# A change to a kernel

A Trainium2 kernel in raw Bass. Each change is traced through the code before it is run; then its result is given, and at the end why.

## The inputs

From the reference program:

~~~python
D_MODEL = 1024
BATCH = 1
SEQ = 128
DEPTH = 1
DEC_BATCH = 1
DEC_SEQ = 128
PAST_LEN = 128
GRID_W = 64
N_HEADS = 8
HEAD_K = D_MODEL // N_HEADS
HEAD_V = D_MODEL // N_HEADS
HGRN_K = N_HEADS * HEAD_K
HGRN_V = N_HEADS * HEAD_V
CHUNK = 16
CONV_DIM = D_MODEL // 2
CONV_WIDTH = 31
N_EXPERTS = 64
N_GROUPS = 8
TOPK_GROUPS = 4
TOP_K = 8
EXPERT_FF = 256
SHARED_FF = 256
ROUTED_SCALE = 2.5
N_MOD = 6
EPS = 1e-6
IN_COLS = 3 * HGRN_K + 2 * HGRN_V + 2 * CONV_DIM + 2 * D_MODEL
kernel_name = 'hybrid_hgrn2_conformer_moe_prefix_diffusion'
_drawn_inputs = setup_inputs
def setup_inputs(seed: int = 0) -> dict:
    key = jax.random.key(seed)
    ks = jax.random.split(key, 32)
    def nrm(k, shape, scale):
        return jax.random.normal(k, shape, jnp.float32) * scale
    d = D_MODEL
    return {
        'x_prompt': nrm(ks[0], (BATCH, SEQ, d), 1.0),
        'x_sample': nrm(ks[1], (DEC_BATCH, DEC_SEQ, d), 1.0),
        'state_hgrn': nrm(ks[2], (DEC_BATCH, DEPTH, 2, N_HEADS, HEAD_K, HEAD_V), 0.3),
        'c': nrm(ks[3], (DEC_BATCH, d), 1.0),
        'c_ctx': nrm(ks[4], (d,), 1.0),
        'w_ada': nrm(ks[5], (DEPTH, d, N_MOD * d), 0.5 * d ** -0.5),
        'b_ada': nrm(ks[6], (DEPTH, N_MOD * d), 0.02),
        'norm1_g': 1.0 + nrm(ks[7], (DEPTH, d), 0.02),
        'w_in': nrm(ks[8], (DEPTH, d, IN_COLS), d ** -0.5),
        'hgrn_lb_logits': nrm(ks[9], (DEPTH, 2, HGRN_K), 0.5),
        'hgrn_norm_g': 1.0 + nrm(ks[10], (DEPTH, HGRN_V), 0.02),
        'w_proj_hgrn': nrm(ks[11], (DEPTH, HGRN_V, d), HGRN_V ** -0.5),
        'conv_dw_w': nrm(ks[12], (DEPTH, CONV_WIDTH, CONV_DIM), CONV_WIDTH ** -0.5),
        'conv_dw_b': nrm(ks[13], (DEPTH, CONV_DIM), 0.02),
        'conv_norm_g': 1.0 + nrm(ks[14], (DEPTH, CONV_DIM), 0.02),
        'conv_norm_b': nrm(ks[15], (DEPTH, CONV_DIM), 0.02),
        'w_proj_conv': nrm(ks[16], (DEPTH, CONV_DIM, d), CONV_DIM ** -0.5),
        'w_out': nrm(ks[17], (DEPTH, d, d), d ** -0.5),
        'norm2_g': 1.0 + nrm(ks[18], (DEPTH, d), 0.02),
        'w_router': nrm(ks[19], (DEPTH, d, N_EXPERTS), d ** -0.5),
        'router_bias': nrm(ks[20], (DEPTH, N_EXPERTS), 0.01),
        'w_expert_gate_up': nrm(ks[21], (DEPTH, N_EXPERTS, d, 2 * EXPERT_FF), d ** -0.5),
        'w_expert_down': nrm(ks[22], (DEPTH, N_EXPERTS, EXPERT_FF, d), EXPERT_FF ** -0.5),
        'w_shared_gate_up': nrm(ks[23], (DEPTH, d, 2 * SHARED_FF), d ** -0.5),
        'w_shared_down': nrm(ks[24], (DEPTH, SHARED_FF, d), SHARED_FF ** -0.5),
        'final_norm_g': 1.0 + nrm(ks[25], (d,), 0.02),
    }
def setup_inputs(seed=0):
    import zlib
    import numpy as np
    out = dict(_drawn_inputs(seed))
    spreads = {}
    factors = {'state_hgrn': 8.0,
     'norm1_g': 2.875,
     'hgrn_norm_g': 6.231,
     'conv_dw_b': 19.177,
     'conv_norm_g': 29.614,
     'conv_norm_b': 37.912,
     'final_norm_g': 7.965,
     'norm2_g': 4.464,
     'router_bias': 3.184}
    for name, (base, spread) in spreads.items():
        noise = np.random.default_rng([zlib.crc32(name.encode()), seed]).standard_normal(out[name].shape)
        drawn = base * np.exp(spread * noise) if base else spread * noise
        out[name] = jnp.asarray(drawn.astype(out[name].dtype))
    for name, factor in factors.items():
        out[name] = (out[name] * factor).astype(out[name].dtype)
    return out
~~~

## The kernel

This version passes the check below. Parts that the changes do not touch are left out, as marked.

~~~python
from contextlib import ExitStack
import concourse.bass as bass
from concourse import mybir
from concourse.alu_op_type import AluOpType as ALU
ACT = mybir.ActivationFunctionType
F32 = mybir.dt.float32
F32R = mybir.dt.float32r
I32 = mybir.dt.int32
U32 = mybir.dt.uint32
AX = mybir.AxisListType.X
P = 128
D = 1024
KD = D // P
NS = 2
T = NS * P
H = 8
NE = 64
FF = 256
TOPK = 8
ROUTED_SCALE = 2.5
EPS = 1e-6
# ... lines 22 to 25 left out
C = 64
LEVELS = 7
NX = T * TOPK // C
NI = NE + NX
ITERS = NI // 4
MAIN = NE // 4
BIG = 3.0e38
USE_IF = True
C_ID, C_MASK = 0, P
C_TRI = C_MASK + LEVELS * P
C_TRIE = C_TRI + P
C_IOTA = C_TRIE + NE
# ... lines 38 to 40 left out
C_ALL = C_SUM + NS
# ... lines 42 to 45 left out
M_SH1, M_SC1, M_GT1, M_SH2, M_SC2, M_GT2 = 0, 8, 16, 24, 32, 40
# ... lines 47 to 50 left out
        self.eng, self.sem, self.n = eng, sem, 0
    def mark(self, instruction):
        instruction.then_inc(self.sem, 1)
        self.n += 1
        return self.n
    def wait(self, n=None):
        self.eng.wait_ge(self.sem, self.n if n is None else n)
    def step(self, instruction):
        self.mark(instruction)
        self.wait()
def build(nc, A, outs):
    y_prompt, y_sample, new_state = outs
    ctx = ExitStack()
    with ctx:
        def at(name, kb, shape, dt=F32):
            return nc.alloc_sbuf_tensor_at(name, shape, dt, offset=BASE + int(kb * KB))
        def sem(name):
            return ctx.enter_context(nc.semaphore(name))
# ... lines 69 to 73 left out
        x_t = at("x_t", 96, [P, KD, T])
        h_t = at("h_t", 104, [P, KD, T])
# ... lines 76 to 85 left out
        tmp = at("tmp", 185, [P, 2, 512])
        consts = at("consts", 189, [P, C_ALL])
        vec = at("vec", 194.5, [P, P])
        small = at("small", 195, [P, 256])
        ones = at("ones", 196, [P, P])
# ... lines 91 to 99 left out
        w_gu = [at(f"w_gu{i}", 24 * i, [P, KD, 2 * FF]) for i in range(4)]
        w_dn = [at(f"w_dn{i}", 24 * i + 16, [P, 2, D]) for i in range(4)]
# ... lines 102 to 108 stand in the diff
        sel_t = [at(f"sel_t{i}", 154 + i, [P, T], F32R) for i in range(2)]
        act_t = at("act_t", 156, [P, 2, P])
        act_r = at("act_r", 157, [P, 2 * P])
        sil = at("sil", 158, [P, 2 * P])
        y_hi = [at(f"y_hi{i}", 160 + 2 * i, [P, 512], F32R) for i in range(2)]
        y_lo = [at(f"y_lo{i}", 164 + 2 * i, [P, 512], F32R) for i in range(2)]
        fin_g = at("fin_g", 168, [P, D])
        pos_i = at("pos_i", 172, [P, NS, NI + 4])
        comb_i = at("comb_i", 173, [P, NS, NI + 4])
        comb_p = [at(f"comb_p{i}", 174 + i / 32, [P, NS, 2]) for i in range(2)]
        w_slot = [at(f"w_slot{i}", 174.125 + i / 32, [P, 1]) for i in range(2)]
        e_row = at("e_row", 174.5, [P, NX + 4], I32)
# ... lines 121 to 128 stand in the diff
        bank = [pb(f"bank{i}") for i in range(8)]
        y_acc = [[bank[4 + 2 * s + h] for h in range(2)] for s in range(NS)]
        ident = consts[:, C_ID:C_ID + P]
        def sm(lo, n):
            return small[:, lo:lo + n]
        csil = sm(0, 16)
        gain1 = sm(16, 16)
        gain2 = sm(32, 16)
# ... lines 137 to 141 left out
        ssq_c = sm(100, 2)
        rms_c = sm(102, 2)
# ... lines 144 to 151 stand in the diff
        mod_v = mod[:, :, :]
        s_x, s_cst, s_rows, s_s0, s_wr, s_fing = map(sem, ("x_loaded", "consts_loaded", "rows_loaded", "s0_loaded", "router_loaded", "fing_loaded"))
        s_w = [sem(f"ring_loaded{i}") for i in range(4)]
        s_gu = [sem(f"gu_loaded{i}") for i in range(4)]
        s_dn = [sem(f"dn_loaded{i}") for i in range(4)]
        s_init = sem("init_done")
        own_dve, own_act, own_pool = sem("own_dve"), sem("own_act"), sem("own_pool")
# ... lines 159 to 165 left out
        proj_ready = sem("proj_ready")
        act_evac, dve_evac = sem("act_evac"), sem("dve_evac")
# ... lines 168 to 171 left out
        conv_done, mean_ready, cen_done, csq_done = map(sem, ("conv_done", "mean_ready", "centred", "conv_squared"))
        cvar_ready, cms_done, crms_done, cdiag_done = map(sem, ("cvar_ready", "cms_done", "crms_done", "cdiag_done"))
        cb_ready, cn_done, cs_done, cact_done = map(sem, ("conv_bcast_ready", "conv_normed", "conv_sig", "conv_act"))
        o_ready, o_copied, osq_ready = sem("o_ready"), sem("o_copied"), sem("o_ssq_ready")
        oms_done, orms_done = sem("o_ms_done"), sem("o_rms_done")
# ... lines 177 to 197 stand in the diff
        blocks = [(f"ada{j}", cols(w_ada, 512 * j)) for j in range(4)]
        ada_after = {name: 4 + n for n, name in enumerate(("u1", "u2", "q0", "zf0", "zb0", "q1", "zf1", "zb1"))}
# ... lines 200 to 214 left out
        gu_src = A["w_expert_gate_up"][0].rearrange("e (p k) f -> e p k f", k=KD)
        dn_src = A["w_expert_down"][0].rearrange("e (c p) d -> e p c d", p=P)
        fills, n_act, n_dve = [], 0, 0
        for name, n, by in ([(f"xt{j}", 1, "act") for j in range(4)] + [(f"h{j}", 1, "dve") for j in range(4)]
                            + [("u1", 2, "act"), ("u2", 2, "act"), ("q0", 2, "act"), ("zf0", 2, "act"), ("zb0", 2, "act"),
# ... lines 220 to 226 stand in the diff
                    fills.append((name, j, act_evac, n_act))
                else:
# ... lines 229 to 231 left out
        def fill_bank(name, j=0):
            return bank[fill_no[name, j] % 4]
# ... lines 234 to 239 left out
        def evacuated(eng, name, j=0):
            eng.wait_ge(fills[fill_no[name, j]][2], fills[fill_no[name, j]][3])
        def filled(eng, name, j=0):
            eng.wait_ge(proj_ready, fill_no[name, j] + 1)
# ... lines 244 to 266 left out
        selm = r(NS * NE).rearrange("p (s e) -> p s e", s=NS)
# ... lines 268 to 270 left out
        comb = r(NS * NE).rearrange("p (s e) -> p s e", s=NS)
        wsum = r(2)
        wrec = r(2)
        posm = r(NS * NE).rearrange("p (s e) -> p s e", s=NS)
# ... lines 275 to 279 left out
        neg = r(P)
# ... lines 281 to 307 left out
        def _(sp):
# ... lines 309 to 311 left out
            for s, name in enumerate(("x_prompt", "x_sample")):
                sp.dma_start(x_tok[:, s, :], A[name][0]).then_inc(s_x, 16)
            for n, (name, src) in enumerate(blocks):
                if n >= 4:
                    released(sp, blocks[n - 4][0])
                sp.dma_start(tile_of(name), src).then_inc(s_w[n % 4], 16)
                if name == "ph1":
                    released(sp, "pc")
                    sp.dma_start(w_r[:, :, :], A["w_router"][0].rearrange("(k p) e -> p k e", p=P)).then_inc(s_wr, 16)
                if name == "v0":
# ... lines 322 to 327 stand in the diff
                    sp.dma_start(w_sg[:, :, :], cols(A["w_shared_gate_up"][0], 0)).then_inc(s_sg, 16)
                    sp.dma_start(fin_g[:, :], A["final_norm_g"].rearrange("(a d) -> a d", a=1).broadcast_to([P, D])).then_inc(s_fing, 16)
            def load(slot, e):
                sp.dma_start(w_gu[slot][:, :, :], gu_src[e]).then_inc(s_gu[slot], 16)
                sp.dma_start(w_dn[slot][:, :, :], dn_src[e]).then_inc(s_dn[slot], 16)
            last = {i: max(n for n in range(len(blocks)) if n % 4 == i) for i in range(4)}
            for slot, over in ((1, (1, 2)), (0, (0, 1)), (2, (3,)), (3, ())):
                for i in over:
                    released(sp, blocks[last[i]][0])
                if slot == 2:
                    released(sp, "wo1")
# ... lines 339 to 364 stand in the diff
            sp.wait_ge(s_state, 16)
            sp.wait_ge(s_out, 32)
        @block.gpsimd
        def _(pool):
            own = Own(pool, own_pool)
            def rsqrt(out, in_, n):
                return nc.gpsimd.tensor_tensor(out, in_, mhalf[:, 0:n], ALU.pow)
# ... lines 372 to 392 left out
            for level in range(LEVELS):
# ... lines 394 to 404 left out
                nc.gpsimd.tensor_tensor(kf[:, :, 0, :], kf[:, :, 0, :], tf[:, :, 1, 0:1].broadcast_to([P, nb, m]), ALU.mult).then_inc(k_done, 1)
                nc.gpsimd.tensor_tensor(kb[:, :, 1, :], kb[:, :, 1, :], tb[:, :, 0, 0:1].broadcast_to([P, nb, m]), ALU.mult).then_inc(k_done, 1)
# ... lines 407 to 416 stand in the diff
            for x, dst in loads_small[1::2]:
                act.dma_start(dst, x).then_inc(s_rows, 16)
            act.wait_ge(s_x, 32)
            for s in range(NS):
                junk = tmp[:, :, :].rearrange("p a n -> p (a n)")
                if s:
                    own.wait()
# ... lines 424 to 529 left out
            o_and_squares(3)
# ... lines 531 to 568 stand in the diff
                    act.wait_ge(dn_ready, p * 2 + (h + 1))
                    nc.scalar.activation(y_hi[h][:, :], bank[(3 - b, 2 + b)[h]][:, :], ACT.Copy).then_inc(hi_ready, 1)
# ... lines 571 to 579 stand in the diff
            V = nc.vector
# ... lines 581 to 733 left out
            for j in range(4):
# ... lines 735 to 738 left out
                V.tensor_tensor(dd, dd, gb[:, 2 * j:2 * j + 2, :].rearrange("p h t -> p (h t)"), ALU.add).then_inc(merged, 1)
            for j in range(4):
                key = (f"wo{j // 2}", j % 2)
                filled(dve, *key)
                for kk in range(2):
                    for s in range(NS):
                        k = 2 * j + kk
# ... lines 746 to 778 stand in the diff
                    own.mark(V.max(top[:, s, g, :], sel[:, s, 8 * g:8 * g + 8]))
            own.wait()
# ... lines 781 to 809 left out
            V.tensor_tensor(nxt[0:NE, 3:4], nxt[0:NE, 0:1], nxt[0:NE, 2:3], ALU.add).then_inc(nx_done, 1)
# ... lines 811 to 814 left out
            own.mark(V.tensor_scalar(hot[0:NE, :], iota_x, endx[0:NE, 0:1], None, ALU.is_ge))
            own.mark(V.tensor_scalar(hot2[0:NE, :], iota_x, endx[0:NE, 1:2], None, ALU.is_ge))
# ... lines 817 to 852 stand in the diff
                V.tensor_copy(w_slot[b][0:C, :], bank[0][0:C, T:T + 1])
                V.tensor_copy(w_slot[b][C:P, :], bank[0][C:P, T + 1:T + 2]).then_inc(pt_evac, 1)
# ... lines 855 to 894 stand in the diff
            mm = nc.tensor.matmul
# ... lines 896 to 898 left out
            def open_fill(name, j=0):
                n = fill_no[name, j]
                if n >= 4:
                    pe.wait_ge(fills[n - 4][2], fills[n - 4][3])
                return bank[n % 4]
# ... lines 904 to 908 left out
            def to_channels(name, src, j):
                b = open_fill(*name)
                for kk in range(2):
                    for s in range(NS):
                        k = 2 * j + kk
                        ins = nc.tensor.transpose(b[:, kk * T + s * P:kk * T + (s + 1) * P], src[:, s, k * P:(k + 1) * P], ident)
                return ins
# ... lines 916 to 1090 left out
            final_states(3)
            project("ph0", o_t, before_k=lambda k: pe.wait_ge(ob_used, k // 2 + 1))
# ... lines 1093 to 1125 stand in the diff
            mm(bank[5][:, NE:2 * NE], tri, mask[:, 1, :], start=True, stop=False)
            mm(bank[5][:, NE:2 * NE], ones[:, :], mask[:, 0, :], start=False, stop=True)
# ... lines 1128 to 1139 stand in the diff
                out = bank[5][:, 320 + s * NX:320 + (s + 1) * NX]
                mm(out, tmp[0:NE, 0, s * P:(s + 1) * P], hot[0:NE, :], start=True, stop=False)
                mm(out, neg[0:NE, :], hotb[0:NE, :], start=False, stop=True)
# ... lines 1143 to 1155 stand in the diff
                    for n, (s, part) in enumerate(((0, h_hi), (0, h_lo), (1, h_hi), (1, h_lo))):
                        ins = mm(bank[half][:, i * P:(i + 1) * P], part[:, s, k, :], sel_p[b][:, s, :], start=(n == 0), stop=(n == 3))
                ins.then_inc(gbk_ready if half else ga_ready, 1)
            def turn(b):
                for s in range(NS):
                    nc.tensor.transpose(bank[0][:, s * P:(s + 1) * P], sel_p[b][:, s, :].bitcast(F32), ident)
# ... lines 1162 to 1190 stand in the diff
                for k in range(KD):
# ... lines 1192 to 1209 stand in the diff
                for h, out in enumerate((other, gu_bank)):
                    for c in range(2):
                        for e in range(2):
# ... lines 1213 to 1220 stand in the diff
            with pe.Fori(0, ITERS) as i:
                iteration[0] = i
# ... lines 1223 to 1225 left out
                            pair(b, i * 2 + b)
                else:
# ... lines 1228 to 1240 stand in the diff
def constants():
    import numpy as np
# ... lines 1243 to 1254 left out
def kernel(**inputs):
# ... lines 1256 to 1260 left out
    for name in INPUTS:
        array = np.ascontiguousarray(inputs[name])
        arrays[f"in_{name}"] = array
        aps[name] = nc.dram_tensor(f"in_{name}", array.shape, mybir.dt.from_np(array.dtype), kind="ExternalInput").ap()
    arrays["in_consts"] = constants()
    aps["consts"] = nc.dram_tensor("in_consts", (P, C_ALL), F32, kind="ExternalInput").ap()
# ... lines 1267 to 1271 left out
~~~

## The check

Each version is built for the chip and then run in the instruction-level simulator with its race detector on. The run must end, and the outputs must be finite and agree with the reference within bounds. A version can fail by a data race, a semaphore race, a deadlock, NaN or inf, wrong values, a read of memory that it has not written, or a refusal by the build. The simulator fills memory that was never written with NaN and refuses most reads of bytes that still belong to an earlier tile.

## Change 1, to the kernel above

~~~diff
--- before.py
+++ after.py
@@ -102,7 +102,6 @@
         h_hi = at("h_hi", 112, [P, NS, KD, P], F32R)
         h_lo = at("h_lo", 120, [P, NS, KD, P], F32R)
         x1 = at("x1", 128, [P, NS, D])
-        xn2 = at("xn2", 136, [P, NS, D])
         g2row = at("g2row", 136, [P, NS, D])
         xg = [at(f"xg{i}", 144 + 4 * i, [P, KD, P]) for i in range(2)]
         sel_p = [at(f"sel_p{i}", 152 + i, [P, NS, P], F32R) for i in range(2)]
@@ -121,8 +120,12 @@
         act_s = at("act_s", 176, [P, 2, T])
         sil_s = at("sil_s", 178, [P, 2, T])
         w_sg = at("w_sg", 80, [P, KD, 2 * FF])
-        w_sd = at("w_sd", 104, [P, 2, D])
+        w_sd = at("w_sd", 160, [P, 2, D])
+        ms2 = at("ms2", 158, [P, T])
+        inv2 = at("inv2", 159, [P, T])
+        h_full = at("h_full", 96, [P, NS, KD, P])
         fin = at("fin", 96, [P, NS, D])
+        fin_sq = at("fin_sq", 112, [P, NS, D])
         rt = at("rt", 197, [P, 2048])
         def pb(name):
             return ctx.enter_context(nc.psum_tensor(name, [P, 512], F32))
@@ -144,8 +147,6 @@
         ssq_o = sm(104, 16)
         rms_o = sm(120, 16)
         mhalf = sm(136, 16)
-        ssq2 = sm(152, 2)
-        rms2 = sm(154, 2)
         ssqf = sm(156, 2)
         rmsf = sm(158, 2)
         nwork = small[0:1, 162:163].bitcast(I32)
@@ -177,21 +178,20 @@
         odiag_done, ob_ready, ob_used = sem("o_diag_done"), sem("o_bcast_ready"), sem("o_normed")
         kt_ready, kt_copied, st_ready, st_copied, s_state = map(sem, ("k_tok_ready", "k_tok_copied", "state_ready", "state_copied", "state_stored"))
         merged = sem("merged")
-        tt_ready, tt_copied = sem("x1_tok_ready"), sem("x1_tok_copied")
-        ssq2_done, rms2_done, xn2_done = sem("ssq2_done"), sem("rms2_done"), sem("xn2_done")
+        x1_sq, ssq2_ready, ms2_done, inv2_done = sem("x1_squared"), sem("ssq2_ready"), sem("ms2_done"), sem("inv2_done")
+        x1n_done, h2_done, shared_done, zeroed = sem("x1_normed"), sem("h2_done"), sem("shared_done"), sem("halves_zeroed")
         lg_ready, lg_sig, lg_mask = sem("logits_ready"), sem("scores_done"), sem("mask_done")
-        hr_ready, hr_hi, hr_done = sem("h2_tok_ready"), sem("h2_hi_done"), sem("h2_tok_done")
+        hr_lo = sem("h2_lo_done")
         s_sg, s_sd = sem("shared_gate_up_loaded"), sem("shared_down_loaded")
         cnt_ready, nx_done, end_ready, oh_done = map(sem, ("count_ready", "nx_done", "end_ready", "onehot_done"))
         posm_done, pt1_ready, pt1_copied = sem("posm_done"), sem("post_ready"), sem("post_copied")
         items_ready, items_done = sem("items_ready"), sem("items_done")
-        gr_ready, gr_done = sem("g2row_ready"), sem("g2row_done")
         built, ga_ready, ga_evac, gbk_ready, gbk_evac = map(sem, ("built", "gather_a", "gather_a_evac", "gather_b", "gather_b_evac"))
         pt_ready, pt_evac = sem("sel_t_ready"), sem("sel_t_evac")
         gu_ready, sil_ready, act_ready = sem("gu_ready"), sem("sil_ready"), sem("act_ready")
         t_ready, t_evac = sem("act_t_ready"), sem("act_t_evac")
         dn_ready, hi_ready, y_ready = sem("dn_ready"), sem("y_hi_ready"), sem("y_split_ready")
-        loop_done, y_done, x2_done, f_ssq, f_rms, out_done, s_out = map(sem, ("loop_done", "y_done", "x2_done", "final_ssq", "final_rms", "out_done", "stored"))
+        loop_done, y_done, x2_done, sqf_done, f_ssq, f_rms, out_done, s_out = map(sem, ("loop_done", "y_done", "x2_done", "x2_squared", "final_ssq", "final_rms", "out_done", "stored"))
         def cols(w, c0):
             return w.rearrange("(k p) c -> p k c", p=P)[:, :, c0:c0 + 512]
         w_ada, w_in = A["w_ada"][0], A["w_in"][0]
@@ -220,7 +220,7 @@
                                ("q1", 2, "act"), ("zf1", 2, "act"), ("zb1", 2, "act"), ("v0", 2, "act"), ("v1", 2, "act"),
                                ("og0", 2, "dve"), ("og1", 2, "dve"), ("ga0", 2, "act"), ("ga1", 2, "act"), ("gb0", 2, "act"),
                                ("gb1", 2, "act"), ("pc", 4, "dve"), ("kt", 4, "act"), ("st", 4, "act"), ("ph0", 2, "dve"), ("ph1", 2, "dve"), ("wo0", 2, "dve"), ("wo1", 2, "dve"),
-                               ("t1", 4, "act"), ("n2", 4, "dve"), ("hr", 4, "dve"), ("sg", 1, "act"), ("su", 1, "dve")]):
+                               ("t1", 4, "act"), ("g2", 4, "act"), ("hr", 4, "act"), ("sg", 1, "act"), ("su", 1, "dve")]):
             for j in range(n):
                 if by == "act":
                     n_act += 1
@@ -322,6 +322,7 @@
                     sp.dma_start(s0[:, :, :], A["state_hgrn"][0, 0].rearrange("a h k v -> k (a h) v")).then_inc(s_s0, 16)
                 if name == "ph1":
                     evacuated(sp, "st", 3)
+                    sp.dma_start(w_sd[:, :, :], A["w_shared_down"][0].rearrange("(k p) c -> p k c", p=P)).then_inc(s_sd, 16)
                     sp.dma_start(new_state[0, 0].rearrange("a h k v -> k (a h) v"), s_new[:, :, :]).then_inc(s_state, 16)
                 if name == "wo1":
                     sp.wait_ge(ob_used, 4)
@@ -339,26 +340,31 @@
                 if slot == 3:
                     sp.wait_ge(proj_ready, fill_no["su", 0] + 1)
                 load(slot, slot)
+            def slots_free(i, b, down):
+                if down:
+                    sp.wait_ge(dn_ready, i * 4 + (2 * b - 2))
+                else:
+                    sp.wait_ge(gu_ready, i * 2 + (b - 1))
             with sp.Fori(1, MAIN) as i:
-                for slot in range(4):
-                    if slot % 2 == 0:
-                        sp.wait_ge(dn_ready, i * 4 - 2 + 2 * (slot // 2))
-                    load(slot, i * 4 + slot)
+                for b in range(2):
+                    slots_free(i, b, False)
+                    for slot in (2 * b, 2 * b + 1):
+                        sp.dma_start(w_gu[slot][:, :, :], gu_src[i * 4 + slot]).then_inc(s_gu[slot], 16)
+                    slots_free(i, b, True)
+                    for slot in (2 * b, 2 * b + 1):
+                        sp.dma_start(w_dn[slot][:, :, :], dn_src[i * 4 + slot]).then_inc(s_dn[slot], 16)
             sp.wait_ge(items_done, 2)
+            n = sp.value_load(nwork, min_val=0, max_val=NI)
             with sp.Fori(MAIN, ITERS) as i:
-                def extra():
-                    for slot in range(4):
-                        e = sp.value_load(e_row[0:1, bass.ds(i * 4 + (slot - NE), 1)], min_val=0, max_val=NE - 1)
-                        if slot % 2 == 0:
-                            sp.wait_ge(dn_ready, i * 4 - 2 + 2 * (slot // 2))
-                        sp.dma_start(w_gu[slot][:, :, :], gu_src[bass.ds(e, 1)].rearrange("a p k f -> (a p) k f")).then_inc(s_gu[slot], 16)
-                        sp.dma_start(w_dn[slot][:, :, :], dn_src[bass.ds(e, 1)].rearrange("a p c d -> (a p) c d")).then_inc(s_dn[slot], 16)
-                if USE_IF:
-                    n = sp.value_load(nwork, min_val=0, max_val=NI)
-                    with sp.If(n > i * 4):
-                        extra()
-                else:
-                    extra()
+                with sp.If(n > i * 4):
+                    for b in range(2):
+                        experts = [sp.value_load(e_row[0:1, bass.ds(i * 4 + (slot - NE), 1)], min_val=0, max_val=NE - 1) for slot in (2 * b, 2 * b + 1)]
+                        slots_free(i, b, False)
+                        for slot, e in zip((2 * b, 2 * b + 1), experts):
+                            sp.dma_start(w_gu[slot][:, :, :], gu_src[bass.ds(e, 1)].rearrange("a p k f -> (a p) k f")).then_inc(s_gu[slot], 16)
+                        slots_free(i, b, True)
+                        for slot, e in zip((2 * b, 2 * b + 1), experts):
+                            sp.dma_start(w_dn[slot][:, :, :], dn_src[bass.ds(e, 1)].rearrange("a p c d -> (a p) c d")).then_inc(s_dn[slot], 16)
             for s, out in enumerate((y_prompt, y_sample)):
                 sp.wait_ge(out_done, s + 1)
                 sp.dma_start(out[0], fin[:, s, :]).then_inc(s_out, 16)
@@ -407,10 +413,23 @@
             for g in range(4):
                 pool.wait_ge(oms_done, g + 1)
                 rsqrt(rms_o[:, 4 * g:4 * g + 4], ssq_o[:, 4 * g:4 * g + 4], 4).then_inc(orms_done, 1)
-            pool.wait_ge(ssq2_done, 1)
-            rsqrt(rms2, ssq2, 2).then_inc(rms2_done, 1)
-            pool.wait_ge(f_ssq, 1)
-            rsqrt(rmsf, ssqf, 2).then_inc(f_rms, 1)
+            pool.wait_ge(ms2_done, 1)
+            nc.gpsimd.tensor_tensor(inv2[:, :], ms2[:, :], mhalf[:, 0:1].broadcast_to([P, T]), ALU.pow).then_inc(inv2_done, 1)
+            pool.wait_ge(inv2_done, 1)
+            for j in (2, 3):
+                nc.gpsimd.tensor_tensor(h_t[:, 2 * j:2 * j + 2, :], x_t[:, 2 * j:2 * j + 2, :], inv2[:, :].unsqueeze(1).broadcast_to([P, 2, T]), ALU.mult).then_inc(x1n_done, 1)
+            for j in range(4):
+                evacuated(pool, "hr", j)
+                s, hf = j // 2, j % 2
+                ps = slice(64 * hf, 64 * hf + 64)
+                nc.gpsimd.tensor_tensor(h_lo[:, s, :, ps], h_full[:, s, :, ps], h_hi[:, s, :, ps].bitcast(F32), ALU.subtract).then_inc(hr_lo, 1)
+            pool.wait_ge(shared_done, 1)
+            for h in range(2):
+                nc.gpsimd.memset(y_hi[h][:, :].bitcast(F32), 0.0).then_inc(zeroed, 1)
+                nc.gpsimd.memset(y_lo[h][:, :].bitcast(F32), 0.0).then_inc(zeroed, 1)
+            for s in range(NS):
+                pool.wait_ge(f_ssq, s + 1)
+                rsqrt(rmsf[:, s:s + 1], ssqf[:, s:s + 1], 1).then_inc(f_rms, 1)
         @block.scalar
         def _(act):
             own = Own(act, own_act)
@@ -531,38 +550,36 @@
             four_heads("kt", k_tok, 3)
             for j in range(4):
                 four_heads("st", s_new, j)
-            for s in range(NS):
-                for hf in range(2):
-                    filled(act, "t1", 2 * s + hf)
-                    nc.scalar.activation(x1[:, s, hf * 512:(hf + 1) * 512], fill_bank("t1", 2 * s + hf)[:, :], ACT.Copy).then_inc(act_evac, 1)
-            evacuated(act, "t1", 3)
-            for s in range(NS):
-                junk = tmp[:, :, :].rearrange("p a n -> p (a n)")
-                if s == 0:
-                    act.wait_ge(osq_ready, 4)
-                    act.wait_ge(ob_ready, 4)
-                else:
-                    own.wait()
-                own.mark(nc.scalar.activation(junk, x1[:, s, :], ACT.Square, accum_out=ssq2[:, s:s + 1]))
+            act.wait_ge(ob_ready, 4)
+            for j in range(4):
+                evacuated(act, f"wo{j // 2}", j % 2)
+                if j >= 2:
+                    act.wait_ge(ssq2_ready, j - 1)
+                nc.scalar.activation(tmp[:, j % 2, :], x_t[:, 2 * j:2 * j + 2, :].rearrange("p k t -> p (k t)"), ACT.Square).then_inc(x1_sq, 1)
+            for name, dst in (("t1", x1), ("g2", g2row)):
+                for s in range(NS):
+                    for hf in range(2):
+                        filled(act, name, 2 * s + hf)
+                        nc.scalar.activation(dst[:, s, hf * 512:(hf + 1) * 512], fill_bank(name, 2 * s + hf)[:, :], ACT.Copy).then_inc(act_evac, 1)
             act.wait_ge(lg_ready, 1)
             act.wait_ge(s_state, 16)
             nc.scalar.activation(rt[:, 0:NS * NE], bank[4][:, 0:NS * NE], ACT.Sigmoid).then_inc(lg_sig, 1)
             for j in range(4):
                 filled(act, "hr", j)
                 s, hf = j // 2, j % 2
-                nc.scalar.activation(h_hi[:, s, :, 64 * hf:64 * hf + 64].rearrange("t k p -> t p k"),
-                                     fill_bank("hr", j)[:, :].rearrange("t (p k) -> t p k", k=KD), ACT.Copy).then_inc(hr_hi, 1)
+                src = fill_bank("hr", j)[:, :].rearrange("t (p k) -> t p k", k=KD)
+                ps = slice(64 * hf, 64 * hf + 64)
+                nc.scalar.activation(h_hi[:, s, :, ps].rearrange("t k p -> t p k"), src, ACT.Copy)
+                nc.scalar.activation(h_full[:, s, :, ps].rearrange("t k p -> t p k"), src, ACT.Copy).then_inc(act_evac, 1)
             filled(act, "sg", 0)
             nc.scalar.activation(sil_s[:, :, :].rearrange("p c t -> p (c t)"), fill_bank("sg")[:, :], ACT.Silu).then_inc(act_evac, 1)
-            filled(act, "su")
-            act.dma_start(w_sd[:, :, :], A["w_shared_down"][0].rearrange("(k p) c -> p k c", p=P)).then_inc(s_sd, 16)
             act.wait_ge(ga_ready, 1)
             nc.scalar.activation(xg[0][:, 0:4, :].rearrange("p k n -> p (k n)"), bank[0][:, :], ACT.Copy).then_inc(ga_evac, 1)
             def pair(b, p):
+                act.wait_ge(ga_ready, p + 2)
+                nc.scalar.activation(xg[1 - b][:, 0:4, :].rearrange("p k n -> p (k n)"), bank[0][:, :], ACT.Copy).then_inc(ga_evac, 1)
                 act.wait_ge(gu_ready, p + 1)
                 nc.scalar.activation(sil[:, :], bank[2 + b][:, 0:FF], ACT.Silu).then_inc(sil_ready, 1)
-                act.wait_ge(ga_ready, p + 2)
-                nc.scalar.activation(xg[1 - b][:, 0:4, :].rearrange("p k n -> p (k n)"), bank[0][:, :], ACT.Copy).then_inc(ga_evac, 1)
                 act.wait_ge(t_ready, p + 1)
                 nc.scalar.activation(act_t[:, :, :].rearrange("p c n -> p (c n)"), bank[2 + b][:, 0:2 * P], ACT.Copy).then_inc(t_evac, 1)
                 for h in range(2):
@@ -571,9 +588,7 @@
             loop(act, pair)
             for s in range(NS):
                 act.wait_ge(x2_done, s + 1)
-                if s:
-                    own.wait()
-                own.mark(nc.scalar.activation(tmp[:, :, :].rearrange("p a n -> p (a n)"), fin[:, s, :], ACT.Square, accum_out=ssqf[:, s:s + 1]))
+                nc.scalar.activation(fin_sq[:, s, :], fin[:, s, :], ACT.Square, accum_out=ssqf[:, s:s + 1]).then_inc(sqf_done, 1)
         @block.vector
         def _(dve):
             own = Own(dve, own_dve)
@@ -746,33 +761,39 @@
                         dst = x_t[:, k, s * P:(s + 1) * P]
                         ins = V.scalar_tensor_tensor(dst, fill_bank(*key)[:, kk * T + s * P:kk * T + (s + 1) * P], mod_v[:, M_GT1 + k, s:s + 1], dst, ALU.mult, ALU.add)
                 ins.then_inc(dve_evac, 1)
-            dve.wait_ge(own_act, 4)
-            V.tensor_scalar(ssq2, ssq2, 1.0 / D, EPS, ALU.mult, ALU.add).then_inc(ssq2_done, 1)
-            dve.wait_ge(rms2_done, 1)
-            for s in range(NS):
-                V.tensor_scalar(xn2[:, s, :], x1[:, s, :], rms2[:, s:s + 1], None, ALU.mult).then_inc(xn2_done, 1)
-            for j in range(4):
-                filled(dve, "n2", j)
+            dve.wait_ge(ssq2_ready, 4)
+            V.tensor_scalar(ms2[:, :], bank[4][:, 0:T], 1.0 / D, EPS, ALU.mult, ALU.add).then_inc(ms2_done, 1)
+            dve.wait_ge(inv2_done, 1)
+            for j in range(2):
+                own.mark(V.tensor_tensor(h_t[:, 2 * j:2 * j + 2, :], x_t[:, 2 * j:2 * j + 2, :], inv2[:, :].unsqueeze(1).broadcast_to([P, 2, T]), ALU.mult))
+            own.wait()
+            for j in range(4):
+                if j >= 2:
+                    dve.wait_ge(x1n_done, j - 1)
                 for kk in range(2):
                     for s in range(NS):
                         k = 2 * j + kk
-                        src = fill_bank("n2", j)[:, kk * T + s * P:kk * T + (s + 1) * P]
-                        ins = V.tensor_scalar(h_t[:, k, s * P:(s + 1) * P], src, gain2[:, 2 * k + s:2 * k + s + 1],
-                                              mod_v[:, M_SH2 + k, s:s + 1], ALU.mult, ALU.add)
-                ins.then_inc(dve_evac, 1)
-            for j in range(4):
-                filled(dve, "hr", j)
-                dve.wait_ge(hr_hi, j + 1)
-                s, hf = j // 2, j % 2
-                V.tensor_tensor(h_lo[:, s, :, 64 * hf:64 * hf + 64].rearrange("t k p -> t p k"),
-                                fill_bank("hr", j)[:, :].rearrange("t (p k) -> t p k", k=KD),
-                                h_hi[:, s, :, 64 * hf:64 * hf + 64].rearrange("t k p -> t p k").bitcast(F32), ALU.subtract).then_inc(dve_evac, 1)
+                        hh = h_t[:, k, s * P:(s + 1) * P]
+                        ins = V.tensor_scalar(hh, hh, gain2[:, 2 * k + s:2 * k + s + 1], mod_v[:, M_SH2 + k, s:s + 1], ALU.mult, ALU.add)
+                ins.then_inc(h2_done, 1)
+            iota2 = consts[:, C_IOTA:C_IOTA + C].unsqueeze(1).broadcast_to([P, 2, C])
+            def one_hots(b, p2):
+                for s in range(NS):
+                    V.tensor_tensor(sel_p[b][:, s, :].rearrange("t (e j) -> t e j", e=2), iota2,
+                                    pos_i[:, s, bass.ds(p2, 2)].unsqueeze(2).broadcast_to([P, 2, C]), ALU.is_equal)
+                ins = V.tensor_copy(comb_p[b][:, :, :], comb_i[:, :, bass.ds(p2, 2)])
+                ins.then_inc(built, 1)
+            dve.wait_ge(s_state, 16)
+            own.mark(V.memset(selm, -BIG))
+            own.mark(V.memset(neg, -1.0))
+            own.mark(V.memset(pos_i[:, :, NI:NI + 4], -1.0))
+            own.mark(V.memset(comb_i[:, :, NI:NI + 4], 0.0))
+            own.mark(V.memset(e_row[:, :], 0))
+            V.memset(sel_t[1][:, :].bitcast(F32), 0.0).then_inc(y_ready, 2)
             dve.wait_ge(lg_sig, 1)
             dve.wait_ge(s_rows, 16 * 12)
             for s in range(NS):
                 own.mark(V.tensor_tensor(sel[:, s, :], score[:, s, :], b_router[:, :], ALU.add))
-            own.mark(V.memset(selm, -BIG))
-            own.mark(V.memset(neg, -1.0))
             own.wait()
             for s in range(NS):
                 for g in range(8):
@@ -817,36 +838,19 @@
             own.step(V.tensor_scalar(hotb[0:NE, :], iota_x, endx[0:NE, 1:2], 1.0, ALU.subtract, ALU.add))
             own.step(V.tensor_tensor(hot[0:NE, :], hot2[0:NE, :], hot[0:NE, :], ALU.subtract))
             V.scalar_tensor_tensor(hotb[0:NE, :], hotb[0:NE, :], float(C), hot[0:NE, :], ALU.mult, ALU.mult).then_inc(oh_done, 1)
+            for s in range(NS):
+                own.mark(V.tensor_scalar(pos_i[:, s, 0:NE], posm[:, s, :], 1.0, None, ALU.subtract))
+                own.mark(V.tensor_copy(comb_i[:, s, 0:NE], comb[:, s, :]))
+            own.wait()
+            one_hots(0, 0)
             dve.wait_ge(pt1_ready, 1)
-            pos_t = tmp[0:NE, 0, 0:T]
-            comb_t = tmp[0:NE, 0, T:2 * T]
             V.tensor_copy(tmp[0:NE, 0, :], bank[6][0:NE, :]).then_inc(pt1_copied, 1)
             dve.wait_ge(items_ready, 1)
-            own.mark(V.memset(pos_i[:, :, NI:NI + 4], -1.0))
-            own.mark(V.memset(comb_i[:, :, NI:NI + 4], 0.0))
-            own.mark(V.memset(e_row[:, :], 0))
-            own.wait()
             own.mark(V.tensor_copy(e_row[0:1, 0:NX], bank[5][0:1, 256:256 + NX]))
             own.mark(V.tensor_scalar(nwork, bank[5][0:1, 296:297], float(NE), None, ALU.add))
             for s in range(NS):
-                own.mark(V.tensor_scalar(pos_i[:, s, 0:NE], posm[:, s, :], 1.0, None, ALU.subtract))
-                own.mark(V.tensor_copy(comb_i[:, s, 0:NE], comb[:, s, :]))
                 own.mark(V.tensor_scalar(pos_i[:, s, NE:NI], bank[5][:, 320 + s * NX:320 + (s + 1) * NX], 1.0, None, ALU.subtract))
                 V.tensor_copy(comb_i[:, s, NE:NI], bank[5][:, 384 + s * NX:384 + (s + 1) * NX]).then_inc(items_done, 1)
-            for j in range(4):
-                s, hf = j // 2, j % 2
-                dve.wait_ge(gr_ready, j + 1)
-                V.tensor_copy(g2row[:, s, hf * 512:(hf + 1) * 512], bank[4 + j][:, :]).then_inc(gr_done, 1)
-            filled(dve, "su")
-            evacuated(dve, "sg")
-            V.tensor_tensor(act_s[:, :, :].rearrange("p c t -> p (c t)"), sil_s[:, :, :].rearrange("p c t -> p (c t)"), fill_bank("su")[:, :], ALU.mult).then_inc(dve_evac, 1)
-            iota2 = consts[:, C_IOTA:C_IOTA + C].unsqueeze(1).broadcast_to([P, 2, C])
-            def one_hots(b, p2):
-                for s in range(NS):
-                    V.tensor_tensor(sel_p[b][:, s, :].rearrange("t (e j) -> t e j", e=2), iota2,
-                                    pos_i[:, s, bass.ds(p2, 2)].unsqueeze(2).broadcast_to([P, 2, C]), ALU.is_equal)
-                ins = V.tensor_copy(comb_p[b][:, :, :], comb_i[:, :, bass.ds(p2, 2)])
-                ins.then_inc(built, 1)
             def transposed(b, p1):
                 dve.wait_ge(pt_ready, p1)
                 V.tensor_copy(sel_t[b][:, :], bank[0][:, 0:T])
@@ -855,40 +859,36 @@
             def right_half(b, p1):
                 dve.wait_ge(gbk_ready, p1)
                 V.tensor_copy(xg[b][:, 4:8, :].rearrange("p k n -> p (k n)"), bank[1][:, :]).then_inc(gbk_evac, 1)
-            own.mark(V.memset(sel_t[1][:, :].bitcast(F32), 0.0))
-            V.memset(y_hi[1][:, :].bitcast(F32), 0.0).then_inc(y_ready, 1)
-            own.wait()
-            V.memset(y_lo[1][:, :].bitcast(F32), 0.0).then_inc(y_ready, 1)
-            one_hots(0, 0)
+            filled(dve, "su")
+            evacuated(dve, "sg")
+            V.tensor_tensor(act_s[:, :, :].rearrange("p c t -> p (c t)"), sil_s[:, :, :].rearrange("p c t -> p (c t)"), fill_bank("su")[:, :], ALU.mult).then_inc(dve_evac, 1)
+            one_hots(1, 2)
             right_half(0, 1)
             transposed(0, 1)
             def pair(b, p):
-                one_hots(1 - b, p * 2 + 2)
+                right_half(1 - b, p + 2)
                 dve.wait_ge(sil_ready, p + 1)
                 dve.wait_ge(pt_evac, p + 1)
                 V.scalar_tensor_tensor(act_r[:, :], bank[2 + b][:, FF:2 * FF], w_slot[b][:, 0:1], sil[:, :], ALU.mult, ALU.mult).then_inc(act_ready, 1)
-                right_half(1 - b, p + 2)
                 transposed(1 - b, p + 2)
+                one_hots(b, p * 2 + 4)
                 for h in range(2):
                     dve.wait_ge(hi_ready, p * 2 + (h + 1))
                     V.tensor_tensor(y_lo[h][:, :], bank[(3 - b, 2 + b)[h]][:, :], y_hi[h][:, :].bitcast(F32), ALU.subtract).then_inc(y_ready, 1)
             loop(dve, pair)
             V.memset(small[:, 179:180], 0.0).then_inc(loop_done, 1)
-            dve.wait_ge(y_done, 1)
-            for s in range(NS):
+            dve.wait_ge(s_fing, 16)
+            for s in range(NS):
+                dve.wait_ge(y_done, s + 1)
                 for hf in range(2):
                     c = slice(hf * 512, (hf + 1) * 512)
-                    own.step(V.tensor_tensor(fin[:, s, c], g2row[:, s, c], y_acc[s][hf][:, :], ALU.mult))
-                    ins = V.tensor_tensor(fin[:, s, c], fin[:, s, c], x1[:, s, c], ALU.add)
-                    if hf:
-                        ins.then_inc(x2_done, 1)
-                    else:
-                        own.mark(ins)
-            dve.wait_ge(own_act, 6)
-            V.tensor_scalar(ssqf, ssqf, 1.0 / D, EPS, ALU.mult, ALU.add).then_inc(f_ssq, 1)
-            dve.wait_ge(f_rms, 1)
-            dve.wait_ge(s_fing, 16)
-            for s in range(NS):
+                    own.mark(V.tensor_tensor(fin[:, s, c], g2row[:, s, c], y_acc[s][hf][:, :], ALU.mult))
+                own.wait()
+                V.tensor_tensor(fin[:, s, :], fin[:, s, :], x1[:, s, :], ALU.add).then_inc(x2_done, 1)
+            for s in range(NS):
+                dve.wait_ge(sqf_done, s + 1)
+                V.tensor_scalar(ssqf[:, s:s + 1], ssqf[:, s:s + 1], 1.0 / D, EPS, ALU.mult, ALU.add).then_inc(f_ssq, 1)
+                dve.wait_ge(f_rms, s + 1)
                 V.scalar_tensor_tensor(fin[:, s, :], fin[:, s, :], rmsf[:, s:s + 1], fin_g[:, :], ALU.mult, ALU.mult).then_inc(out_done, 1)
         @block.tensor
         def _(pe):
@@ -1093,33 +1093,53 @@
             project("ph1", o_t)
             pe.wait_ge(merged, 4)
             project("wo0", ga)
+            def sum_squares(j):
+                pe.wait_ge(x1_sq, j + 1)
+                if j == 0:
+                    pe.wait_ge(o_copied, 4)
+                for c in range(2):
+                    ins = mm(bank[4][:, 0:T], ones[:, :], tmp[:, j % 2, c * T:(c + 1) * T], start=(j == 0 and c == 0), stop=(j == 3 and c == 1))
+                ins.then_inc(ssq2_ready, 1)
+            def to_tokens(name, src, j):
+                s, hf = j // 2, j % 2
+                b = open_fill(name, j)
+                for i in range(4):
+                    ins = nc.tensor.transpose(b[:, i * P:(i + 1) * P], src[:, 4 * hf + i, s * P:(s + 1) * P], ident)
+                ins.then_inc(proj_ready, 1)
+            sum_squares(0)
             project("wo1", ga)
-            def to_tokens(name, src):
-                for j in range(4):
-                    s, hf = j // 2, j % 2
-                    b = open_fill(name, j)
-                    for i in range(4):
-                        ins = nc.tensor.transpose(b[:, i * P:(i + 1) * P], src[:, 4 * hf + i, s * P:(s + 1) * P], ident)
-                    ins.then_inc(proj_ready, 1)
-            evacuated(pe, "wo1", 1)
-            to_tokens("t1", x_t)
-            pe.wait_ge(xn2_done, 2)
-            for j in range(4):
-                to_channels(("n2", j), xn2, j).then_inc(proj_ready, 1)
-            evacuated(pe, "n2", 3)
+            sum_squares(1)
+            sum_squares(2)
+            to_tokens("t1", x_t, 0)
+            sum_squares(3)
+            for j in range(1, 4):
+                to_tokens("t1", x_t, j)
+            for j in range(4):
+                s, hf = j // 2, j % 2
+                b = open_fill("g2", j)
+                for i in range(4):
+                    ins = mm(b[:, i * P:(i + 1) * P], mod_v[:, M_GT2 + 4 * hf + i, s:s + 1].broadcast_to([P, P]), ident, start=True, stop=True)
+                ins.then_inc(proj_ready, 1)
             pe.wait_ge(s_wr, 16)
+            pe.wait_ge(ms2_done, 1)
             for s in range(NS):
                 for k in range(KD):
+                    if s == 0 and k % 2 == 0:
+                        pe.wait_ge(h2_done, k // 2 + 1)
                     ins = mm(bank[4][:, s * NE:(s + 1) * NE], h_t[:, k, s * P:(s + 1) * P], w_r[:, k, :], start=(k == 0), stop=(k == KD - 1))
             ins.then_inc(lg_ready, 1)
-            to_tokens("hr", h_t)
+            for j in range(4):
+                to_tokens("hr", h_t, j)
+            def shared_up(name, c):
+                b = open_fill(name) if c == 0 else fill_bank(name)
+                col = (0 if name == "sg" else FF) + c * P
+                for k in range(KD):
+                    ins = mm(b[:, c * T:(c + 1) * T], w_sg[:, k, col:col + P], h_t[:, k, :], start=(k == 0), stop=(k == KD - 1))
+                if c:
+                    ins.then_inc(proj_ready, 1)
             pe.wait_ge(s_sg, 16)
-            for name, col in (("sg", 0), ("su", FF)):
-                b = open_fill(name)
-                for c in range(2):
-                    for k in range(KD):
-                        ins = mm(b[:, c * T:(c + 1) * T], w_sg[:, k, col + c * P:col + (c + 1) * P], h_t[:, k, :], start=(k == 0), stop=(k == KD - 1))
-                ins.then_inc(proj_ready, 1)
+            shared_up("sg", 0)
+            shared_up("sg", 1)
             tri = consts[:, C_TRI:C_TRI + P]
             pe.wait_ge(lg_mask, 1)
             mm(bank[5][:, 0:NE], tri, mask[:, 0, :], start=True, stop=True)
@@ -1128,12 +1148,14 @@
             for s in range(NS):
                 ins = mm(bank[5][0:NE, 128:129], mask[:, s, :], ones[:, 0:1], start=(s == 0), stop=(s == 1))
             ins.then_inc(cnt_ready, 1)
+            shared_up("su", 0)
             pe.wait_ge(nx_done, 1)
             mm(bank[5][0:NE, 130:131], consts[0:NE, C_TRIE:C_TRIE + NE], nxt[0:NE, 3:4], start=True, stop=True).then_inc(end_ready, 1)
             for s in range(NS):
                 nc.tensor.transpose(bank[6][0:NE, s * P:(s + 1) * P], posm[:, s, :], ident)
                 ins = nc.tensor.transpose(bank[6][0:NE, T + s * P:T + (s + 1) * P], comb[:, s, :], ident)
             ins.then_inc(pt1_ready, 1)
+            shared_up("su", 1)
             pe.wait_ge(oh_done, 1)
             pe.wait_ge(pt1_copied, 1)
             for s in range(NS):
@@ -1143,13 +1165,6 @@
                 mm(bank[5][:, 384 + s * NX:384 + (s + 1) * NX], tmp[0:NE, 0, T + s * P:T + (s + 1) * P], hot[0:NE, :], start=True, stop=True)
             mm(bank[5][0:1, 256:256 + NX], consts[0:NE, C_ECOL:C_ECOL + 1], hot[0:NE, :], start=True, stop=True)
             mm(bank[5][0:1, 296:297], nxt[0:NE, 3:4], ones[0:NE, 0:1], start=True, stop=True).then_inc(items_ready, 1)
-            pe.wait_ge(items_done, 2)
-            for j in range(4):
-                s, hf = j // 2, j % 2
-                for i in range(4):
-                    k = 4 * hf + i
-                    ins = mm(bank[4 + j][:, i * P:(i + 1) * P], mod_v[:, M_GT2 + k, s:s + 1].broadcast_to([P, P]), ident, start=True, stop=True)
-                ins.then_inc(gr_ready, 1)
             def gather(b, half, p1):
                 for i in range(4):
                     k = 4 * half + i
@@ -1162,29 +1177,37 @@
                 for s in range(NS):
                     ins = mm(bank[0][:, T:T + 2], sel_p[b][:, s, :].bitcast(F32), comb_p[b][:, s, :], start=(s == 0), stop=(s == 1))
                 ins.then_inc(pt_ready, 1)
-            def scatter(b, h, start=False):
-                for s in range(NS):
-                    for part in ((y_hi,) if start else (y_hi, y_lo)):
-                        ins = mm(y_acc[s][h][:, :], sel_t[b][:, s * P:(s + 1) * P], part[1 if start else h][:, :], start=start, stop=False)
+            def scatter(b, s, h, last=False):
+                for part in (y_hi, y_lo):
+                    ins = mm(y_acc[s][h][:, :], sel_t[b][:, s * P:(s + 1) * P], part[h][:, :], start=False, stop=(last and part is y_lo))
                 return ins
-            pe.wait_ge(gr_done, 4)
-            pe.wait_ge(y_ready, 2)
-            for h in range(2):
-                scatter(1, h, start=True)
             pe.wait_ge(built, 1)
-            evacuated(pe, "hr", 2)
+            pe.wait_ge(hr_lo, 4)
             evacuated(pe, "hr", 3)
             gather(0, 0, 1)
             gather(0, 1, 1)
+            pe.wait_ge(items_done, 2)
+            pe.wait_ge(s_sd, 16)
+            evacuated(pe, "su")
+            for s in range(NS):
+                for hf in range(2):
+                    for c in range(2):
+                        ins = mm(y_acc[s][hf][:, :], act_s[:, c, s * P:(s + 1) * P], w_sd[:, c, hf * 512:(hf + 1) * 512], start=(c == 0), stop=False)
+            ins.then_inc(shared_done, 1)
             pe.wait_ge(ga_evac, 1)
             turn(0)
             evacuated(pe, "sg")
-            evacuated(pe, "su")
+            pe.wait_ge(zeroed, 4)
             def pair(b, p):
                 slots = (2 * b, 2 * b + 1)
-                i = p // 2 if isinstance(p, int) else iteration[0]
+                i = iteration[0]
                 gu_bank, other = bank[2 + b], bank[3 - b]
+                pe.wait_ge(built, p + 2)
+                pe.wait_ge(pt_evac, p + 1)
+                gather(1 - b, 0, p + 2)
                 pe.wait_ge(gbk_evac, p + 1)
+                gather(1 - b, 1, p + 2)
+                pe.wait_ge(ga_evac, p + 1)
                 pe.wait_ge(y_ready, p * 2 + 1)
                 for e in range(2):
                     pe.wait_ge(s_gu[slots[e]], i * 16 + 16)
@@ -1192,18 +1215,17 @@
                     for e in range(2):
                         ins = mm(gu_bank[e * C:(e + 1) * C, :], xg[b][:, k, e * C:(e + 1) * C], w_gu[slots[e]][:, k, :], start=(k == 0), stop=(k == KD - 1))
                 ins.then_inc(gu_ready, 1)
-                pe.wait_ge(y_ready, p * 2 + 2)
-                scatter(1 - b, 1)
-                pe.wait_ge(built, p + 2)
-                pe.wait_ge(pt_evac, p + 1)
-                gather(1 - b, 0, p + 2)
+                for h in range(2):
+                    if h:
+                        pe.wait_ge(y_ready, p * 2 + 2)
+                    for s in range(NS):
+                        scatter(1 - b, s, h)
+                pe.wait_ge(ga_evac, p + 2)
+                turn(1 - b)
                 pe.wait_ge(act_ready, p + 1)
                 for c in range(2):
                     ins = nc.tensor.transpose(gu_bank[:, c * P:(c + 1) * P], act_r[:, c * P:(c + 1) * P], ident)
                 ins.then_inc(t_ready, 1)
-                gather(1 - b, 1, p + 2)
-                pe.wait_ge(ga_evac, p + 2)
-                turn(1 - b)
                 for e in range(2):
                     pe.wait_ge(s_dn[slots[e]], i * 16 + 16)
                 pe.wait_ge(t_evac, p + 1)
@@ -1213,8 +1235,6 @@
                             ins = mm(out[e * C:(e + 1) * C, :], act_t[:, c, e * C:(e + 1) * C], w_dn[slots[e]][:, c, h * 512:(h + 1) * 512],
                                      start=(c == 0), stop=(c == 1))
                     ins.then_inc(dn_ready, 1)
-                pe.wait_ge(y_ready, p * 2 + 3)
-                scatter(b, 0)
             iteration = [None]
             if USE_IF:
                 n = pe.value_load(nwork, min_val=0, max_val=NI)
@@ -1228,13 +1248,10 @@
                     for b in range(2):
                         pair(b, i * 2 + b)
             pe.wait_ge(loop_done, 1)
-            scatter(1, 1)
-            pe.wait_ge(s_sd, 16)
-            for s in range(NS):
-                for hf in range(2):
-                    for c in range(2):
-                        ins = mm(y_acc[s][hf][:, :], act_s[:, c, s * P:(s + 1) * P], w_sd[:, c, hf * 512:(hf + 1) * 512], start=False, stop=(c == 1))
-            ins.then_inc(y_done, 1)
+            for s in range(NS):
+                for h in range(2):
+                    ins = scatter(1, s, h, last=True)
+                ins.then_inc(y_done, 1)
 INPUTS = ["x_prompt", "x_sample", "state_hgrn", "c", "c_ctx", "w_ada", "b_ada", "norm1_g", "w_in", "hgrn_lb_logits", "hgrn_norm_g",
           "w_proj_hgrn", "conv_dw_w", "conv_dw_b", "conv_norm_g", "conv_norm_b", "w_proj_conv", "w_out", "norm2_g", "w_router",
           "router_bias", "w_expert_gate_up", "w_expert_down", "w_shared_gate_up", "w_shared_down", "final_norm_g"]
~~~

### Trace

1. The diff, in order.
- Tiles: `xn2` goes. `w_sd` moves to 160 KB (over `y_hi`, `y_lo`), `ms2` is at 158 (over `sil`), `inv2` at 159, `h_full` at 96 (over `x_t`), `fin_sq` at 112 (over `h_hi`).
- Semaphores are renamed. Fills: `g2` replaces `n2`, and `hr` goes to "act".
- SP: loads `w_sd` at "ph1", splits the waits for gate-up and down slots, and loads `n` once.
- Pool: pow over `ms2`, half of the normalisation, `h_lo`, memsets of `y_hi`/`y_lo`, and a per-stream final pow.
- ACT: squares into `tmp`, t1 and g2 copies, `h_hi` plus `h_full`, reordered `pair`.
- DVE: normalises in `h_t`, moves memsets and `one_hots(0, 0)` earlier, moves the `act_s` product after the items, reorders `pair`.
- PE: `sum_squares` in bank 4, g2 fills, split `shared_up`, gathers and shared down before the loop, reordered `pair`, final scatter.

2. Does the bank 4 sum stay intact? `start=(j == 0 and c == 0)` opens it, and `project("wo1")` and t1 use only fill banks 0 to 3. ACT square j reuses `tmp[:, j % 2]` after `ssq2_ready` j-1: j=2 waits for 1, j=3 for 2, which are the matmuls of squares 0 and 1. Logits reuse bank 4 after `ms2_done`. This closes.

3. Does `h_full` overwrite live `x_t`? PE passes `h2_done` 4 before the hr transposes. That count follows DVE's products and Pool's `x1n_done` 2, while the t1 transposes are earlier on PE. ACT writes only after `filled(act, "hr", j)`, so the readers are done. Token fill t1/0 needs k 0..3, evacuated through `x1_sq` 2; t1/1 comes after `sum_squares(3)`.

4. Is `h_lo` ordered? Pool waits `evacuated(pool, "hr", j)`, whose increment sits on the later ACT copy, and ACT is strict FIFO by the Trainium skill's PSUM page. PE waits `hr_lo` 4. `fin_sq` comes after `x2_done`, hence after every gather.

5. `w_sd` is read by the shared-down matmuls after `s_sd` 16. Pool zeroes the same bytes only after `shared_done` 1, and PE waits `zeroed` 4 before the pairs. Earlier tenants of 158 to 168 KB stand in left-out lines and are not judged.

6. Weight slots. For i=1, b=0 SP waits `gu_ready` 1 and `dn_ready` 2, which pair 0 supplies; b=1 waits 2 and 4. At i=12 the counts are 23, 24 and 46, 48; at i=23 they are 45, 46 and 90, 92. Each count ends the previous user of those slots. No cycle appears, since PE needs pair 2i's slots only after pair 2i-2.

7. `y_ready` starts at 2 through the memset. Pair 0 waits for 1 and 2, pair 1 for 3 and 4, pair 47 for 95 and 96. DVE has reached 2+2p by the end of pair p-1. `then_inc(y_ready, 2)` on a compute instruction is unusual; the skill's overview says compute semaphores go by 1, but no printed builder rule shows a refusal. The final scatter follows `loop_done`.

8. Which banks hold the fills? Counting the printed list: xt 4 and h 4 give 8. The ten pairs u1, u2, q0, zf0, zb0, q1, zf1, zb1, v0, v1 give 28. og0, og1, ga0, ga1, gb0, gb1 give 40. pc, kt, st give 52. ph0, ph1, wo0, wo1 give 60. t1 is 60..63, g2 64..67, hr 68..71, sg 72, su 73. With `bank[fill_no[name, j] % 4]`, hr/2 and hr/3 are banks 2 and 3, sg is bank 0 and su is bank 1. The gathers write `bank[half]`, so `gather(0, 0, 1)` writes bank 0 and `gather(0, 1, 1)` writes bank 1.

9. What kept those banks safe before? DVE did the `act_s` product, after `filled(dve, "su")` and `evacuated(dve, "sg")`, and only then `one_hots(0, 0)`, whose last copy increments `built`. PE's `pe.wait_ge(built, 1)` therefore implied that ACT's Silu had read bank 0 and DVE had read bank 1. That explains how the passing version was safe without waiting on sg or su before the gathers.

10. What does `built` 1 imply now? `one_hots(0, 0)` stands before `dve.wait_ge(pt1_ready, 1)`, and `act_s` comes after the item copies. PE runs `shared_up("su", 1)` into bank 1, then the item matmuls with `items_ready`, then:
`pe.wait_ge(built, 1)`, `pe.wait_ge(hr_lo, 4)`, `evacuated(pe, "hr", 3)`, `gather(0, 0, 1)`, `gather(0, 1, 1)`.
`built` is already 1 from before `pt1_copied`. `evacuated(pe, "hr", 3)` is one `act_evac` short of sg's. `evacuated(pe, "su")` comes only after both gathers.

11. Could another wait order the two sides? DVE must pass `items_ready`, then run two item copies, two more per stream, and only then read `fill_bank("su")`, bank 1. The PE waits on `oh_done` and `pt1_copied` are satisfied before those DVE instructions. `items_done` 2 is waited after the gathers, and even it precedes the `act_s` product. So nothing orders the gather's write of bank 1 with DVE's read of su.

12. Bank 0 has the same gap. ACT's Silu reads sg after `proj_ready`, and PE's gather waits only for hr/3. In time the Silu is probably early, since PE first waits for the whole routing chain, but no semaphore carries that order. In bank 1 the accesses are close: sixteen small matmuls come first on PE against six small operations on DVE. The Trainium skill's PSUM page states that a TensorE write and a VectorE read of one bank and quadrant together raise a collision. If the gather lands first, `act_s` would also take gathered values.

13. The rest of `pair`: gather bank 0 waits `pt_evac` p+1, bank 1 waits `gbk_evac` p+1, and `turn` waits `ga_evac` p+2. `one_hots(b, ...)` overwrites `sel_p[b]` and `comb_p[b]` after pair b's turn and gathers, known through `pt_ready` and `gbk_ready`. These close.

14. Weighing: the missing order on banks 0 and 1 is present on every schedule and comes before the expert loop. Wrong `act_s` values would be its consequence, while the race detector should meet the unordered accesses first. The increment by 2 is a small residual risk. The forecast is a data race in PSUM between the first gather and the readers of the shared expert's fills.

Verdict before the run: it fails with a data race (chance of passing: 9 in 100).

### Result

The version failed with a data race.

~~~text
PsumBankConflict: PSUM bank conflict (core 0): PE WRITE(bank0) and the earlier Activation READ(bank0) both use PSUM bank 0, partitions 0-31, and nothing orders them: the earlier instruction is Activation instruction #124 and engine PE is only synchronized with Activation instructions through #123.
Prior Instruction I-794 : ACT Activation wait:S[proj_ready]>=73 out=[dt.float32@sil_s_117_set:[[512, 128], [1, 512]]] in=[dt.float32@bank0_set:[[512, 128], [1, 512]], 0, 1, 0] func=ActivationFunctionType.Silu  update:S[act_evac]++1
Current Instruction I-3100 :  PE Matmult wait:S[act_evac]>=52 out=[dt.float32@bank0_set:[[512, 128], [1, 128]]] in=[dt.float32r@sel_p0_97_set:[[256, 128], [1, 128]], dt.float32r@h_hi_91_set:[[2048, 128], [1, 128]]] start_tensor_calc=True stop_tensor_calc=False tile_size=(128, 128) tile_position=(0, 0) 
~~~

## Trying a fix

Steps 10 to 12 found this. The message shows its bank 0 half: PE's gather matmul I-3100 waits `act_evac` 52, hr/3, which covers Activation #123; the sg Silu I-794 is #124. Bank 1 lacks su's wait likewise, so each wait moves before its gather.

~~~diff
--- before.py
+++ after.py
@@ -1185,9 +1185,10 @@
             pe.wait_ge(hr_lo, 4)
             evacuated(pe, "hr", 3)
+            evacuated(pe, "sg")
             gather(0, 0, 1)
+            evacuated(pe, "su")
             gather(0, 1, 1)
             pe.wait_ge(items_done, 2)
             pe.wait_ge(s_sd, 16)
-            evacuated(pe, "su")
             for s in range(NS):
                 for hf in range(2):
@@ -1197,5 +1198,4 @@
             pe.wait_ge(ga_evac, 1)
             turn(0)
-            evacuated(pe, "sg")
             pe.wait_ge(zeroed, 4)
             def pair(b, p):
~~~

Bank 0 is written after the Silu and bank 1 after the `act_s` product. Neither reader needs a gather: both fills and `items_ready` precede the waits on PE, and `right_half(0, 1)` follows the product, so no cycle forms. A remaining risk is hidden behind the first fault: the reordered loop. Its printed counts close, so a pass is likelier than not. Chance of passing: 77 in 100.

The patched version passed the check.

The run confirms that the build accepts the moved waits and that the whole check passes; the patched version was not run on a chip. The patch cures the fault in bank 0. The bank 1 half was not tested alone and rests on the code. The patch adds no wait. It takes away only the orders in which the first gather precedes the Silu or the second precedes the `act_s` product, and in those orders the gather would overwrite a fill that is still to be read.

## Why change 1 failed

The rule that decides the case is in the message and in the Trainium skill's PSUM page: engines sharing a bank and quadrant need an order, and a TensorE write overlapping a ScalarE or VectorE read raises a collision and can spoil the read. Before the change, `built` 1 covered both reads. A chip is therefore exposed too, though only if timing makes them overlap or lets the gather win (not run).

The trace in hindsight. Steps 8 to 12 decided it, by the right cause; step 12 names the bank 0 pair that the message reports. Recounted: "act" fills reach 32 after `gb1`, 40 after `st`, 48 after `g2`, 52 after `hr` and 53 at `sg`, which agrees with "one `act_evac` short of sg's". Slot counts 23, 24, 46, 48 at i=12 and `y_ready` 95, 96 for pair 47 also hold.

Step 1 is false in one clause, which the forecast does not rest on: the `act_s` product is not moved after the items, since it already stood after the item copies in the passing kernel. What moved ahead of it, and matters here, is `one_hots(0, 0)`.

The build accepted `then_inc(y_ready, 2)`, which settles step 7's doubt about a refusal. Step 5 left earlier tenants of 158 to 168 KB to unseen lines; the patched version's pass shows no fault there. Step 12's "probably early" is a timing guess.

To carry over. When a signalling operation such as `one_hots(0, 0)` is moved earlier on its engine, list the earlier accesses, reads and writes, that its semaphore used to imply were finished. Check that each of them is still ordered, directly or through other engines, before the waiting engine makes a conflicting access to the same bytes or, in PSUM, any access to the same bank and quadrant.
